# A change to a kernel

A Trainium2 kernel in Tile. Each change is traced through the code before it is run; then its result is given, and at the end why.

## The inputs

From the reference program:

~~~python
D_MODEL = 1024
BATCH = 1
SEQ = 256
DEPTH = 2
GRID_W = 64
CTX_LEN = 256
HEAD_DIM = 64
ATT_HEADS = 8
ATT_KV_HEADS = 2
RWKV_HEADS = 8
NA_HEADS = 8
D_BRANCH = 512
D_KV = ATT_KV_HEADS * HEAD_DIM
DECAY_LORA = 64
ICLR_LORA = 64
GATE_LORA = 128
D_FF = 2816
N_BRANCH = 3
N_MOD = 9
Q_BLOCK = 128
NA_KH_MAX = 8
NA_KW = 16
ROPE_THETA = 10000.0
LN_EPS = 1e-5
RMS_EPS = 1e-6
GN_EPS = 64e-5
ALPHA = (2 * DEPTH) ** 0.25
BETA = (8 * DEPTH) ** -0.25
D_RWKV_IN = 3 * D_BRANCH + 2 * DECAY_LORA + 2 * ICLR_LORA + GATE_LORA
RWKV_SPLITS = (D_BRANCH, 2 * D_BRANCH, 3 * D_BRANCH, 3 * D_BRANCH + 2 * DECAY_LORA, 3 * D_BRANCH + 2 * DECAY_LORA + 2 * ICLR_LORA)
IN_SPLITS = (D_BRANCH, D_BRANCH + D_KV, D_BRANCH + 2 * D_KV, D_BRANCH + 2 * D_KV + D_RWKV_IN, 2 * D_BRANCH + 2 * D_KV + D_RWKV_IN, 3 * D_BRANCH + 2 * D_KV + D_RWKV_IN, 4 * D_BRANCH + 2 * D_KV + D_RWKV_IN)
D_IN = IN_SPLITS[-1] + N_BRANCH * D_MODEL
kernel_name = 'hybrid_gated_mixer_diffusion_block'
~~~

The reference program's inputs, by name, type and shape:

~~~text
x: float32 [1, 256, 1024]
c: float32 [1, 1024]
ctx: float32 [1, 256, 1024]
c_ctx: float32 [1024]
w_ada: float32 [2, 1024, 9216]
b_ada: float32 [2, 9216]
ffn1_wi: float32 [2, 1024, 5632]
ffn1_wo: float32 [2, 2816, 1024]
ffn2_wi: float32 [2, 1024, 5632]
ffn2_wo: float32 [2, 2816, 1024]
ln_g: float32 [2, 3, 1024]
ln_b: float32 [2, 3, 1024]
w_in: float32 [2, 1024, 7296]
att_q_gain: float32 [2, 64]
att_k_gain: float32 [2, 64]
rwkv_mu: float32 [2, 2, 1920]
rwkv_w0: float32 [2, 2, 512]
rwkv_w2: float32 [2, 2, 64, 512]
rwkv_a0: float32 [2, 2, 512]
rwkv_a2: float32 [2, 2, 64, 512]
rwkv_g2: float32 [2, 128, 512]
rwkv_k_k: float32 [2, 512]
rwkv_k_a: float32 [2, 512]
rwkv_r_k: float32 [2, 8, 64]
rwkv_gn_g: float32 [2, 512]
rwkv_gn_b: float32 [2, 512]
na_rpb: float32 [2, 8, 15, 31]
w_branch: float32 [2, 3, 512, 1024]
w_out: float32 [2, 1024, 1024]
~~~

## The kernel

This version passes the check below. Parts that the changes do not touch are left out, as marked.

~~~python
import math
from contextlib import ExitStack, nullcontext
import concourse.bass as bass
import concourse.tile as tile
from concourse import mybir
F32 = mybir.dt.float32
F32R = mybir.dt.float32r
AF = mybir.ActivationFunctionType
ALU = mybir.AluOpType
AX = mybir.AxisListType
PSUM = bass.MemoryType.PSUM
P = 128
D = 1024
KD = 8
SEQ = 256
CTX = 256
NT = SEQ + CTX
FF = 2816
KF = 22
DEPTH = 2
HD = 64
NH = 8
C = 64
NCH = NT // C
GRID_W = 64
# ... lines 26 to 32 left out
LAT = slice(0, SEQ)
CTXS = slice(SEQ, NT)
FULL = slice(0, NT)
# ... lines 36 to 41 left out
ORDER = ([4, 5, 6, 7, 0, 1, 2, 3], [7, 6, 5, 4, 3, 2, 1, 0])
T_Q, T_K, T_V, T_R, T_RK, T_RV, T_WD, T_AD, T_GD, T_NQ, T_NK, T_NV, T_G = (
    0, 4, 5, 6, 10, 14, 18, 19, 20, 21, 25, 29, 33)
class Streams:
    NEAR = 0.3
    def __init__(self, fill, cost):
# ... lines 48 to 53 stand in the diff
            return False
        g = next((g for g in live if self.ready.get(g, 0.0) <= self.t + self.NEAR), None)
        if g is None and self.fill(1):
            self.t += self.cost
            return True
        if g is None:
            g = min(live, key=lambda g: self.ready[g])
        self.t = max(self.t, self.ready.get(g, 0.0))
        try:
            cost, after = next(g)
        except StopIteration:
            self.ready[g] = None
            return True
        self.t += cost
        self.ready[g] = self.t + after
        return True
class Program:
# ... lines 71 to 73 left out
        self.A = A
        self.bgq = []
        self.bgpe = []
    def setup(self, ctx):
        tc, nc, A = self.tc, self.nc, self.A
        self.const = ctx.enter_context(tc.tile_pool(name="const", bufs=1))
        self.pers = ctx.enter_context(tc.tile_pool(name="pers", bufs=8))
        self.wp = ctx.enter_context(tc.tile_pool(name="wp", bufs=2))
        self.aps = ctx.enter_context(tc.tile_pool(name="psa", bufs=2, space=PSUM))
# ... lines 83 to 102 left out
        self.mult = {}
# ... lines 104 to 108 left out
    def bank(self, tag, shape, name):
        if tag == "aux":
            return self.aps.tile(shape, F32, tag=tag, name=name)
        return self.ps.tile(shape, F32, tag=tag, name=name, bufs=self.banks[tag])
    def mixer_consts(self):
# ... lines 114 to 116 left out
        c, nc, A = self.const, self.nc, self.A
# ... lines 118 to 127 left out
        rp = cload("rwp", [P, DEPTH, 9, 4])
# ... lines 129 to 133 left out
        self.wah = c.tile([P, DEPTH, 4, 4], F32, name="wah")
# ... lines 135 to 137 left out
    def ada_blocks(self, l, mods, cb0, ncb):
        nc = self.nc
        st = {}
        n = len(mods)
        def piece(cb, kh, j):
            first, last = kh == 0 and cb == cb0, kh == 1 and cb == cb0 + ncb - 1
            if first and j == 0:
                st["p"] = self.bank("aux", [P, n, 256], "ps_ada")
            raw = self.tmp.tile([P, 4, 256], F32, tag="araw", name="araw", bufs=self.abufs)
# ... lines 147 to 150 left out
            if last and j == n - 1:
                rows = self.tmp.tile([P, n, 256], F32, tag="adarow", name="rows")
                nc.vector.tensor_copy(rows, st["p"])
                p2 = self.bank("aux", [P, n, 2, 4, 2], "ps_ada2")
                kk = slice(2 * cb0, 2 * cb + 2)
# ... lines 156 to 168 left out
    def ada_pieces(self, l, i):
        nc = self.nc
        self.new_mod(l, i)
        st = {}
        def piece(k):
            raw = self.tmp.tile([P, D], F32, tag="araw", name="araw", bufs=2)
# ... lines 175 to 185 left out
        def close():
# ... lines 187 to 190 left out
            rows = st["a"][:, :, 0:256]
# ... lines 192 to 227 left out
    def wload(self, src, n, hold=None):
        nc = self.nc
        raw = self.wp.tile([P, 1024], F32, tag="raw", name="raw", bufs=3)
# ... lines 231 to 243 left out
    def gemm(self, pt, w, xh, xl, first=True, last=True):
# ... lines 245 to 250 left out
    def split(self, hi, lo, src):
        nc = self.nc
        nc.scalar.activation(out=hi, in_=src, func=AF.Copy)
        nc.vector.tensor_tensor(out=lo, in0=src, in1=hi.bitcast(F32), op=ALU.subtract)
# ... lines 255 to 283 left out
    def rstd(self, *args, **kw):
        steps = self.rstd_steps(*args, **kw)
# ... lines 286 to 290 left out
    def rstd_steps(self, sqs, n, cols, scale, eps, tag="aux", after=3.2):
        nc = self.nc
        w = cols.shape[1]
        pt = self.bank(tag, [P, 4, 2], "ps_ss")
# ... lines 295 to 353 left out
        return self.tc.dram_tile([KD, P, NT], F32, name=f"xd{l}_{ln}") if final is None else final
    def make_ready(self, *srcs):
        self.ready = [self.wload(s, 1024) for s in srcs]
    def ffn(self, l, which, halves, nxt_fn, every, final=None, then=()):
# ... lines 358 to 361 left out
        full = slice(halves[0].start, halves[-1].stop)
        with ExitStack() as ctx:
            self.tmp = ctx.enter_context(self.tc.tile_pool(name=f"ft{l}{which}", bufs=2))
# ... lines 365 to 419 left out
            pts = {}
# ... lines 421 to 447 left out
    def start(self, then):
# ... lines 449 to 451 left out
        with ExitStack() as ctx:
            self.tmp = ctx.enter_context(self.tc.tile_pool(name="t0", bufs=2))
# ... lines 454 to 470 left out
                if cb > 0:
                    apply(cb - 1)
            self.make_ready(*then)
            apply(3)
    def proj(self, tile_i, full):
        nc = self.nc
# ... lines 477 to 483 stand in the diff
            for k in range(4):
                c, m = slice(P * k, P * k + P), 4 * h + k
                self.gemm(pt[:, full], [[wh[:, c]], [wl[:, c]]], [self.uh[m][:, full]], [self.ul[m][:, full]],
                          m == 0, m == KD - 1)
                yield cost, 0.0
        return pt
    def transpose4(self, src, dst, n=4):
        nc = self.nc
        pt = self.bank("aux", [P, 4, P], "ps_t")
        for b in range(n):
            nc.tensor.transpose(pt[:, b, :], src[:, P * b:P * b + P], self.ident)
        nc.scalar.activation(out=dst[:, 0:n, :], in_=pt[:, 0:n, :], func=AF.Copy)
    def new_y(self):
        yh = [self.yp.tile([P, NT], F32R, tag="yh", name="yh") for _ in range(4)]
        yl = [self.yp.tile([P, NT], F32R, tag="yl", name="yl") for _ in range(4)]
        return yh, yl
    def attend(self, y, ct, qs, kks, vt, vcol, queries, keys, bias):
        nc = self.nc
        q0, k0, nk = queries.start, keys.start, keys.stop - keys.start
        nkb = nk // P
        po = self.bank("o", [P, SEQ], "ps_o")
        ptss = []
        sums = self.mp.tile([P, 2, 2], F32, tag="sums", name="sums", bufs=4)
        for p in range(2):
            pts = self.mp.tile([P, 4, SEQ], F32, tag="pts", name="pts", bufs=3)
# ... lines 509 to 551 left out
    def bias_tile(self, ct):
        nc = self.nc
        raw = self.mp.tile([P, 12, GRID_W], F32, tag="braw", name="braw", bufs=1)
# ... lines 555 to 559 left out
        bt = self.mp.tile([P, 2, 6 * GRID_W], F32, tag="bias", name="bias", bufs=2)
# ... lines 561 to 563 left out
    def rms(self, i, full, gain):
        nc = self.nc
        n = (full.stop - full.start) // P
        raw = self.fetch(i, full, "raw", 2)
# ... lines 568 to 570 left out
        out = self.mp.tile([P, NT], F32, tag="qk", name="qk", bufs=4)
# ... lines 572 to 618 left out
        for ct in range(4):
# ... lines 620 to 632 left out
    def na(self):
        y, l = self.new_y(), self.l
        def load(ct):
# ... lines 636 to 638 left out
            bias = self.bias_tile(ct)
# ... lines 640 to 643 left out
        for ct in range(4):
            nxt = load(ct + 1) if ct < 3 else None
            q, k, vt, bias = cur
# ... lines 647 to 656 left out
    def merge_pieces(self, z, y, first):
        nc, tok = self.nc, self.tok
        if first:
            self.M = [None] * KD
        st = {}
# ... lines 662 to 678 left out
    def spare_quanta(self):
        nc, tok, l = self.nc, self.tok, self.l
        self.pd = self.tc.dram_tile([57, P, NT], F32, name=f"pd{l}")
        st = {}
# ... lines 683 to 705 left out
        tiles = [(T_K, FULL), (T_V, FULL)] + [(T_Q + c, tok) for c in range(4)]
# ... lines 707 to 709 left out
        tiles = tiles + gates
# ... lines 711 to 715 left out
    def fill(self, n):
        n = min(n, len(self.fq))
        for _ in range(n):
            self.fq.pop(0)()
        return n
    def shift(self, i, full, pt):
        nc, l = self.nc, self.l
        ns = (full.stop - full.start) // SEQ
        yp = self.shp
        out = self.rp.tile([P, NT], F32, tag="sh%d" % (i // 4) if i < 12 else "lora%d" % i, name="sh",
                           bufs=1)
        pv = pt[:, full].rearrange("p (s t) -> p s t", s=ns)
        ov = out[:, full].rearrange("p (s t) -> p s t", s=ns)
        nc.scalar.activation(out=yp[:, 0:ns, 1:SEQ + 1], in_=pv, func=AF.Copy)
        nc.scalar.activation(out=ov, in_=pv, func=AF.Copy, scale=self.c0[:, l, i:i + 1])
        for s in range(2):
            nc.vector.scalar_tensor_tensor(out=ov, in0=yp[:, 0:ns, 2 * s:2 * s + SEQ], scalar=self.mu[:, l, i, s:s + 1],
# ... lines 733 to 739 stand in the diff
        for c in (0, SEQ + 1):
            nc.gpsimd.memset(self.shp[:, :, c:c + 1], 0.0)
        for n, shape in (("marr", [P, 2, P]), ("mlev", [P, 2, C]), ("mblk", [P, 4]), ("center", [P, P])):
            t = self.rp.tile(shape, F32, name="c_" + n, bufs=1)
            nc.sync.dma_start(out=t, in_=self.A[n])
            setattr(self, n, t)
        self.scan0 = self.rp.tile([P, NT], mybir.dt.bfloat16, name="scan0", bufs=1)
        nc.vector.memset(self.scan0, 1.0)
        nc.vector.memset(self.scan0.rearrange("p (j t) -> p j t", t=C)[:, :, 0:1], 0.0)
        first = list(zip((T_WD, T_AD, T_RK, T_RV), ("gm", "ia", "ch", "po")))
        pts = [self.bank(tag, [P, NT], "ps_first") for _, tag in first]
        ws = []
        for i, (t, _) in enumerate(first):
            if i < len(self.ready):
                ws.append(self.ready[i])
                continue
            hold = None
            if i > 1:
                g = [self.lp.tile([P, 4, P], F32, tag="G", name="wG", bufs=12) for _ in range(4)]
                g = [t.rearrange("p j t -> p (j t)").bitcast(F32R) for t in g]
                hold = [g[0:2], g[2:4]]
            ws.append(self.wload(self.A["w_in"][l, t], 1024, hold=hold))
        for h in HALVES:
            for w, pt in zip(ws, pts):
                self.gemm(pt[:, h], w, [u[:, h] for u in self.uh], [u[:, h] for u in self.ul])
        self.wdt = self.shift(T_WD - T_R, FULL, pts[0])
        nc.scalar.activation(out=self.wdt, in_=self.wdt, func=AF.Tanh)
        self.adt = self.shift(T_AD - T_R, FULL, pts[1])
        self.kv0 = pts[2:]
# ... lines 769 to 791 stand in the diff
                    yield 0.0, 0.5
                with self.prio(200):
                    po = self.bank("po", [P, NCH, C], "ps_oo")
                steps = self.chain_steps(sts[ct], po)
# ... lines 796 to 813 stand in the diff
        if pk is None:
            pk = yield from self.proj(T_RK + ct, FULL)
        st["k"] = self.shift(T_RK - T_R + ct, FULL, pk)
        if pv is None:
            yield 0.0, 1.5
            pv = yield from self.proj(T_RV + ct, FULL)
        st["v"] = self.shift(T_RV - T_R + ct, FULL, pv)
        yield 0.0, 1.5
# ... lines 822 to 832 stand in the diff
        sq = self.t()
        nc.scalar.activation(out=sq, in_=k, func=AF.Square, scale=pr[:, 4, ct:ct + 1])
# ... lines 835 to 841 stand in the diff
        for j in range(NCH):
            for p in range(2):
                q = slice(C * (1 - p), C * (1 - p) + C)
                nc.tensor.matmul(pv[q, j, :], v[:, C * j:C * j + C], self.center[:, HD * p:HD * p + HD],
                                 start=True, stop=True)
        for p in range(2):
            o = slice(HD * (1 - p), HD * (1 - p) + HD)
            nc.scalar.activation(out=X[o, 0:4, 0, p, :], in_=pv[o, 4:8, :], func=AF.Copy)
            nc.scalar.activation(out=X[o, 4:8, 0, p, :], in_=pv[o, 0:4, :], func=AF.Copy)
            nc.vector.tensor_copy(X[o, :, 1, p, :], pv[o, ::-1, :])
        yield 1.1, 0.2
        st["X"] = X
        bonus = self.rp.tile([P, NT], F32, tag="bonus", name="bonus", bufs=2)
        nc.vector.scalar_tensor_tensor(out=bonus[:, tok], in0=r[:, tok], scalar=pr[:, 6, ct:ct + 1], in1=k[:, tok],
                                       op0=ALU.mult, op1=ALU.mult)
        pb = self.bank("aux", [P, NT], "ps_bo")
        nc.tensor.matmul(pb[:, tok], self.hdiag, bonus[:, tok], start=True, stop=True)
# ... lines 859 to 884 stand in the diff
            X = sw
            nc.vector.tensor_tensor(out=X, in0=S, in1=sw, op=ALU.subtract)
            last = C - 1
        else:
            X = S
            nc.vector.tensor_tensor(out=ch(X), in0=ch(S)[:, :, C - 1:C].to_broadcast([P, NCH, C]), in1=ch(S),
                                    op=ALU.subtract)
# ... lines 892 to 903 stand in the diff
            jj = slice(4 * jh, 4 * jh + 4)
            nc.vector.scalar_tensor_tensor(out=a[:, :, 0, :], in0=ch(kk)[:, jj], scalar=-1.0, in1=ch(X)[:, jj],
                                           op0=ALU.mult, op1=ALU.mult)
            if need or jh == 0:
                nc.vector.tensor_tensor(out=a[:, :, 1, :], in0=ch(r)[:, jj], in1=ch(Q)[:, jj], op=ALU.mult)
            ar.append(a)
        kt = Q
# ... lines 911 to 926 stand in the diff
            h = slice(HD * p, HD * p + HD)
            pt = self.bank("aux", [P, NCH, C], "ps_kb")
            t = self.lp.tile([P, NCH, C], F32, tag="kb", name="kb", bufs=5)
            for j in range(NCH - p):
                nc.tensor.transpose(pt[:, j, :], flat[h, P * j + C * p:P * j + C * p + P], self.ident[h, h])
            if p == 0:
                nc.scalar.activation(out=t, in_=pt, func=AF.Copy)
            else:
                nc.tensor.matmul(pt[0:C, NCH - 1, :], flat[h, P * NCH - C:P * NCH], self.ident[h, h], start=True,
                                 stop=True)
                nc.tensor.matmul(pt[C:P, NCH - 1, :], flat[h, 0:C], self.ident[h, h], start=True, stop=True)
                nc.scalar.activation(out=t[0:C], in_=pt[0:C], func=AF.Copy)
                nc.scalar.activation(out=t[C:P, 1:NCH, :], in_=pt[C:P, 0:NCH - 1, :], func=AF.Copy)
# ... lines 940 to 948 stand in the diff
        for jh in (1, 0):
            pts = [self.bank("aux", [P, 4, P], f"ps_g{p}") for p in range(2)]
            n = P if 4 * jh < nr else C
            for jj in range(4):
                j = 4 * jh + jj
                for x in range(2):
                    for p in range(2):
                        h = p ^ x
                        rows = slice(HD * p, HD * p + HD)
                        nc.tensor.matmul(pts[p][C * h:C * h + C, jj, 0:n], bk[rows, j, x, :],
                                         ar[jh][rows, jj].rearrange("p a t -> p (a t)")[:, 0:n], start=True, stop=True)
            for p in range(2):
                g = self.lp.tile([P, 4, P], F32, tag="G", name="G", bufs=12)
# ... lines 962 to 1002 stand in the diff
        nc.gpsimd.memset(R.rearrange("p a b -> p (a b)")[:, 0:256:17], 1.0)
        for k in range(15, 0, -1):
            n = 16 - k
            t = tm[:, 0:k * n].rearrange("p (a b) -> p a b", a=k)
            nc.vector.tensor_tensor(out=t, in0=N[:, 0:k, k:k + 1].to_broadcast([P, k, n]),
                                    in1=R[:, k:k + 1, k:16].to_broadcast([P, k, n]), op=ALU.mult)
            nc.vector.tensor_tensor(out=R[:, 0:k, k:16], in0=R[:, 0:k, k:16], in1=t, op=ALU.add)
# ... lines 1010 to 1077 stand in the diff
        X, dirs = st["X"], st["z"]
        units = [(z, p) for z in range(2) for p in range(2)]
        seen = set()
        for s in range(NCH):
            js = [ORDER[z][s] for z in range(2)]
            first = s == 0
            out = [z for z in range(2) if need or js[z] < 4]
            zp = self.bank("ch", [P, 2, C], "ps_z")
            for z, p in units:
                rows = halves[1 - p] if first else slice(0, P)
                nc.tensor.matmul(zp[halves[p], z, :], dirs[z]["G"][p][js[z] // 4][rows, js[z] % 4, 0:C],
                                 X[rows, s, z, p, :], start=True, stop=True)
            zs = self.rp.tile([P, 2, C], F32, tag="zs", name="zs", bufs=1)
            nc.scalar.activation(out=zs, in_=zp, func=AF.Copy)
            if not first:
                for z in out:
                    for p in range(2):
                        h, j = halves[p], js[z]
                        nc.tensor.matmul(po[h, j, :], X[h, s, z, p, :], dirs[z]["ar"][j // 4][h, j % 4, 1, :],
                                         start=p not in seen, stop=False)
# ... lines 1098 to 1115 stand in the diff
                    nc.tensor.matmul(hp[halves[p], z, :], dirs[z]["kb"][p][:, js[z], :], X[:, s, z, p, :],
                                     start=True, stop=True)
                for p in range(2):
                    h = halves[p]
                    if first:
                        nc.vector.tensor_copy(X[h, s + 1, :, p, :], hp[h])
                    else:
                        nc.vector.tensor_tensor(out=X[h, s + 1, :, p, :], in0=hp[h], in1=hq[h], op=ALU.add)
            for z in out:
                for p in range(2):
                    j = js[z]
                    new = p not in seen
# ... lines 1128 to 1139 stand in the diff
        yield 0.0, 1.8
        bc = yield from self.rstd_steps([sq], n, self.hsel, 1.0 / HD, GN_EPS, "po")
        nc.vector.scalar_tensor_tensor(out=os_[:, tok], in0=os_[:, tok], scalar=pr[:, 7, ct:ct + 1], in1=bc,
                                       op0=ALU.mult, op1=ALU.mult)
        nc.vector.scalar_tensor_tensor(out=os_[:, tok], in0=os_[:, tok], scalar=pr[:, 8, ct:ct + 1],
                                       in1=st["bonus"][:, tok], op0=ALU.add, op1=ALU.add)
        yield 1.1, 1.8
# ... lines 1147 to 1153 stand in the diff
        self.l, self.need = l, need
        self.bd = 1
        self.tok = tok = FULL if need else LAT
# ... lines 1157 to 1168 stand in the diff
                self.mp = self.tmp = ctx.enter_context(tc.tile_pool(name=f"m1{l}", bufs=2))
                self.psum(ctx, f"m1{l}", mm=2, s=2, t=1, o=1)
                for n, shape in (("cos", [P, SEQ]), ("sin", [P, SEQ]), ("namask", [P, GRID_W]), ("perm", [P, P])):
                    t = self.mp.tile(shape, F32, name="c_" + n, bufs=1)
                    nc.sync.dma_start(out=t, in_=self.A[n])
                    setattr(self, n, t)
# ... lines 1175 to 1181 stand in the diff
                ya = self.gqa()
                self.bg_all()
                self.fill(max(0, len(self.fq) - 64))
                self.bgq = self.merge_pieces(0, ya, False)
                self.yp = yp[0]
                yn = self.na()
                self.bg_all()
                self.fill(len(self.fq))
                self.bgq = self.merge_pieces(2, yn, False)
                self.bg_all()
            self.tmp = mctx.enter_context(tc.tile_pool(name=f"m3{l}", bufs=2))
            self.psum(mctx, f"m3{l}", mm=4)
            mp = mctx.enter_context(tc.tile_pool(name=f"mh{l}", bufs=KD))
            mh, ml = [[mp.tile([P, NT], F32R, tag=n, name=n) for _ in range(KD)] for n in ("mh", "ml")]
            for h in halves:
                for m in range(KD):
                    self.split(mh[m][:, h], ml[m][:, h], self.M[m][:, h])
# ... lines 1199 to 1233 left out
    def whole(self, out):
# ... lines 1235 to 1237 left out
        for l in range(DEPTH):
            last = l == DEPTH - 1
# ... lines 1240 to 1255 left out
def pack(I):
    import numpy as np
    f = np.float32
    A = {}
# ... lines 1260 to 1278 left out
    rows = [I["rwkv_w0"][:, 0], I["rwkv_w0"][:, 1], I["rwkv_a0"][:, 0], I["rwkv_a0"][:, 1], I["rwkv_k_k"],
# ... lines 1280 to 1297 left out
    half = HD // 2
    inv = (10000.0 ** (-np.arange(0, half, 2, dtype=f) / half)).astype(f)
# ... lines 1300 to 1314 left out
    A["namask"] = np.where(ok, 0.0, NEG).astype(f).reshape(2, P, SEQ)[0, :, 0:GRID_W]
    i = np.arange(C)
    lt = (i[:, None] < i[None, :]).astype(f)
    le = (i[:, None] <= i[None, :]).astype(f)
    marr = np.stack([np.concatenate([lt, le], 1), np.concatenate([lt.T, le.T], 1)], 1)
    A["marr"] = np.concatenate([marr, marr], 0)
# ... lines 1321 to 1328 stand in the diff
def kernel(**inputs):
    import numpy as np
    import concourse.bacc as bacc
    from concourse.bass_utils import run_bass_kernel_spmd
    arrays = pack({k: np.asarray(v) for k, v in inputs.items()})
    nc = bacc.Bacc("TRN2", target_bir_lowering=False, num_devices=1)
# ... lines 1335 to 1342 left out
    return np.ascontiguousarray(y.T).reshape(1, SEQ, D)
~~~

## The check

Each version is built for the chip and then run in the instruction-level simulator with its race detector on. The run must end, and the outputs must be finite and agree with the reference within bounds. A version can fail by a data race, a semaphore race, a deadlock, NaN or inf, wrong values, a read of memory that it has not written, or a refusal by the build. The simulator fills memory that was never written with NaN and refuses most reads of bytes that still belong to an earlier tile. Tile gives a tile its slot at its first write; tiles of one tag take their slots in the order in which the code first writes them, while other ready work may be reordered; a deadlock over slots is found when the kernel is built.

## Change 1, to the kernel above

~~~diff
--- before.py
+++ after.py
@@ -48,6 +48,18 @@
         self.t = 0.0
         self.fill, self.cost = fill, cost
         self.ready = {}
+    def par(self, *gens):
+        ready = {g: self.t for g in gens}
+        while ready:
+            g = min(ready, key=ready.get)
+            try:
+                cost, after = next(g)
+            except StopIteration:
+                del ready[g]
+                continue
+            end = self.t + cost
+            ready[g] = end + after
+            yield cost, max(0.0, min(ready.values()) - end)
     def step(self, streams):
         live = [g for g in streams if self.ready.get(g, 0.0) is not None]
         if not live:
@@ -477,7 +489,7 @@
         pt = self.bank("mm", [P, NT], "ps_p")
         cost = 0.69 if full is FULL else 0.36
         for h in range(2):
-            raw = self.rp.tile([P, NT], F32, tag="praw", name="praw", bufs=2)
+            raw = self.wp.tile([P, 1024], F32, tag="raw", name="raw", bufs=3)[:, 0:NT]
             nc.sync.dma_start(out=raw, in_=self.A["w_in"][self.l, tile_i][:, NT * h:NT * h + NT])
             wh, wl = [self.rp.tile([P, NT], F32R, tag=n, name=n) for n in ("phi", "plo")]
             self.split(wh, wl, raw)
@@ -733,7 +745,7 @@
                                            in1=ov, op0=ALU.mult, op1=ALU.add)
         return out
     def t(self):
-        return self.rp.tile([P, NT], F32, tag="t", name="t", bufs=4)
+        return self.rp.tile([P, NT], F32, tag="t", name="t", bufs=6)
     def rwkv(self):
         nc, l, tok, need = self.nc, self.l, self.tok, self.need
         self.shp = self.rp.tile([P, 2, SEQ + 2], F32, name="shp", bufs=1)
@@ -769,23 +781,40 @@
         self.fq = self.spare_quanta()
         self.fill_to = self.rp, "gm"
         left = 8 * LEFT[l]
-        y = []
+        self.yd = self.tc.dram_tile([4, P, NT], F32, name=f"yd{l}")
         sts = [{} for _ in range(4)]
-        done = {"prep": -1, "chain": -1}
-        mix = Streams(lambda n: len(self.fq) > left and self.fill(n), 0.69 if need else 0.45)
+        done = {"prep": -1, "half": -1, "chain": -1}
+        mix = Streams(lambda n: len(self.fq) > left and self.fill(n), 1.0 if need else 0.75)
+        def heads(ct):
+            yield from self.rwkv_proj(ct, sts[ct])
+            yield from self.rwkv_tokens(ct, sts[ct])
+        def blocks(ct):
+            st = sts[ct]
+            yield from self.blocks16(st)
+            yield from mix.par(*[self.inverse(st, z, ("ia", "aux")[z]) for z in range(2)])
+            done["prep"] = ct
+        def rest(ct):
+            while done["chain"] < ct - 1:
+                yield 0.0, 0.5
+            yield from self.keys(sts[ct]["z"][1])
+            if ct < 3:
+                yield from heads(ct + 1)
         def preps():
             pg = yield from self.proj(T_GD, tok)
             self.gdt = self.shift(T_GD - T_R, tok, pg)
             nc.scalar.activation(out=self.gdt[:, tok], in_=self.gdt[:, tok], func=AF.Tanh, scale=0.5)
             nc.vector.tensor_scalar(out=self.gdt[:, tok], in0=self.gdt[:, tok], scalar1=0.5, scalar2=0.5,
                                     op0=ALU.mult, op1=ALU.add)
+            yield from heads(0)
             for ct in range(4):
-                yield from self.rwkv_proj(ct, sts[ct])
-                while done["chain"] < ct - 2:
+                st = sts[ct]
+                yield from self.rwkv_dirs(ct, st)
+                yield from self.gram(st, 0)
+                yield from self.keys(st["z"][0])
+                while done["half"] < ct - 1:
                     yield 0.0, 0.5
-                yield from self.rwkv_prep(ct, sts[ct])
-                yield from self.inverse(sts[ct]["z"])
-                done["prep"] = ct
+                yield from self.gram(st, 1)
+                yield from mix.par(blocks(ct), rest(ct))
         def chains():
             for ct in range(4):
                 while done["prep"] < ct:
@@ -796,18 +825,19 @@
                 while True:
                     with self.prio(200):
                         try:
-                            said = next(steps)
+                            s, *said = next(steps)
                         except StopIteration:
                             break
+                    if s == NCH // 2:
+                        done["half"] = ct
                     yield said
-                yield from self.rwkv_out(ct, sts[ct], po, y)
+                yield from self.rwkv_out(ct, sts[ct], po)
                 done["chain"] = ct
         streams = [chains(), preps()]
         with self.tc.manual_schedule(engines={mybir.EngineType.PE}):
             while mix.step(streams):
                 pass
         self.fill(len(self.fq) - left)
-        return y
     def rwkv_proj(self, ct, st):
         tok = self.tok
         pk, pv = self.kv0 if ct == 0 else (None, None)
@@ -822,11 +852,11 @@
         pt = yield from self.proj(T_R + ct, tok)
         st["r"] = self.shift(ct, tok, pt)
         yield 0.0, 1.5
-    def rwkv_prep(self, ct, st):
+    def rwkv_tokens(self, ct, st):
         nc, l, tok, need = self.nc, self.l, self.tok, self.need
         pr = self.rwp[:, l]
-        lora = self.rp.tile([P, 2, P], F32, tag="lora", name="lora")
-        nc.sync.dma_start(out=lora, in_=self.A["lora"][l, ct][:, 0:2, :])
+        st["lora"] = self.rp.tile([P, 2, P], F32, tag="lora", name="lora")
+        nc.sync.dma_start(out=st["lora"], in_=self.A["lora"][l, ct][:, 0:2, :])
         g2 = self.rp.tile([P, P], F32, tag="g2", name="g2")
         nc.sync.dma_start(out=g2, in_=self.A["lora"][l, ct][:, 2, :])
         k, v, r = [st[n] for n in "kvr"]
@@ -835,7 +865,7 @@
         bc = yield from self.rstd_steps([sq], 4, self.hsel, 1.0, 1e-12)
         kk = self.rp.tile([P, NT], F32, tag="kk", name="kk", bufs=1)
         nc.vector.scalar_tensor_tensor(out=kk, in0=k, scalar=pr[:, 4, ct:ct + 1], in1=bc, op0=ALU.mult, op1=ALU.mult)
-        st.update(g2=g2)
+        st.update(g2=g2, kk=kk)
         yield 1.1, 0.2
         X = self.lp.tile([P, NCH, 2, 2, C], F32, tag="X", name="X", bufs=2)
         pv = self.bank("aux", [P, NCH, C], "ps_v")
@@ -859,26 +889,33 @@
         nc.vector.tensor_tensor(out=bonus[:, tok], in0=pb[:, tok], in1=v[:, tok], op=ALU.mult)
         st["bonus"] = bonus
         yield 1.1, 0.2
-        st["z"] = []
-        for z in range(2):
-            st["z"].append((yield from self.rwkv_dir(ct, z, r, k, kk, lora)))
-    def rwkv_dir(self, ct, z, r, k, kk, lora):
+    def rwkv_dirs(self, ct, st):
+        nc, l = self.nc, self.l
+        lora = st["lora"]
+        lows = [[], []]
+        first = [self.t() for _ in range(4)]
+        second = [self.t() for _ in range(2)]
+        for i, (x, w) in enumerate(((self.wdt, 0), (self.adt, 2))):
+            pts = [self.bank("aux", [P, NT], "ps_w") for _ in range(2)]
+            for z in range(2):
+                rows = slice(64 * z, 64 * z + 64)
+                nc.tensor.matmul(pts[z], lora[rows, i, :], x[rows, :], start=True, stop=True)
+            for z in range(2):
+                t = first[i] if z == 0 else second[i]
+                nc.scalar.activation(out=t, in_=pts[z], func=AF.Tanh, scale=0.5,
+                                     bias=self.wah[:, l, w + z, ct:ct + 1])
+                lows[z].append(t)
+            yield 2.1, 0.0 if i == 0 else 12.0
+        st["pc"] = self.rp.tile([P, NCH, 2], F32, tag="pc", name="pc", bufs=2)
+        st["z"] = [self.rwkv_dir(ct, z, st, *lows[z], *(first[2:] if z == 0 else [self.t() for _ in range(2)]))
+                   for z in range(2)]
+    def rwkv_dir(self, ct, z, st, sw, ta, S, inv):
         nc, l, tok, need = self.nc, self.l, self.tok, self.need
         pr = self.rwp[:, l]
-        rows = slice(64 * z, 64 * z + 64)
+        r, k, kk = st["r"], st["k"], st["kk"]
         def ch(a):
             return a.rearrange("p (j t) -> p j t", t=C)
-        pw = self.bank("aux", [P, NT], "ps_w")
-        nc.tensor.matmul(pw, lora[rows, 0, :], self.wdt[rows, :], start=True, stop=True)
-        sw = self.t()
-        nc.scalar.activation(out=sw, in_=pw, func=AF.Tanh, scale=0.5, bias=self.wah[:, l, z, ct:ct + 1])
-        yield 1.1, 0.0
-        pa = self.bank("aux", [P, NT], "ps_a")
-        nc.tensor.matmul(pa, lora[rows, 1, :], self.adt[rows, :], start=True, stop=True)
-        ta = self.t()
-        nc.scalar.activation(out=ta, in_=pa, func=AF.Tanh, scale=0.5, bias=self.wah[:, l, 2 + z, ct:ct + 1])
         nc.gpsimd.tensor_scalar(out=sw, in0=sw, scalar1=1.0, scalar2=None, op0=ALU.add)
-        S = self.t()
         nc.vector.tensor_tensor_scan(S, self.scan0, sw, 0.0, ALU.mult, ALU.add)
         if z == 0:
             Q = S
@@ -892,12 +929,17 @@
             Q = sw
             nc.vector.tensor_tensor(out=Q, in0=X, in1=sw, op=ALU.add)
             last = 0
-        inv = self.t()
         nc.scalar.activation(out=inv, in_=Q, func=AF.Exp, scale=-KAPPA, bias=self.lnhalf)
         nc.scalar.activation(out=Q, in_=Q, func=AF.Exp, scale=KAPPA)
         nc.scalar.activation(out=X, in_=X, func=AF.Exp, scale=KAPPA)
-        pc = self.rp.tile([P, NCH], F32, tag="pc", name="pc", bufs=4)
-        nc.vector.tensor_copy(pc, ch(Q)[:, :, last])
+        pc, qe = st["pc"][:, :, z], ch(Q)[:, :, last]
+        pj = self.rp.tile([P, NCH], F32, tag="pj", name="pj", bufs=2)
+        nc.vector.tensor_copy(pj, qe)
+        if z == 0:
+            nc.vector.tensor_copy(pc[:, 0:4], qe[:, 4:8])
+            nc.vector.tensor_copy(pc[:, 4:8], qe[:, 0:4])
+        else:
+            nc.vector.tensor_copy(pc, qe[:, ::-1])
         ar = []
         for jh in range(2):
             a = self.rp.tile([P, 4, 2, C], F32, tag="ar", name="ar", bufs=6)
@@ -911,16 +953,15 @@
         nc.vector.tensor_scalar(out=kt, in0=ta, scalar1=pr[:, 5, ct:ct + 1], scalar2=self.ka2[:, l, ct:ct + 1],
                                 op0=ALU.mult, op1=ALU.add)
         nc.gpsimd.tensor_tensor(out=kt, in0=kt, in1=k, op=ALU.mult)
-        bk = self.rp.tile([P, NCH, 2, C], F32, tag="bk", name="bk", bufs=1)
+        bk = self.rp.tile([P, NCH, 2, C], F32, tag="bk", name="bk", bufs=2)
         nc.vector.tensor_tensor(out=bk[:, :, 1, :], in0=ch(kt), in1=ch(inv), op=ALU.mult)
         bt = ta
         nc.vector.scalar_tensor_tensor(out=bt, in0=ta, scalar=1.0, in1=kk, op0=ALU.add, op1=ALU.mult)
         nc.vector.tensor_tensor(out=bk[:, :, 0, :], in0=ch(bt), in1=ch(inv), op=ALU.mult)
-        yield 1.1, 14.0
-        G = yield from self.gram(z, bk, ar)
-        pcb = pc.unsqueeze(2).to_broadcast([P, NCH, C])
-        for x in range(2):
-            nc.vector.tensor_tensor(out=bk[:, :, x, :], in0=bk[:, :, x, :], in1=pcb, op=ALU.mult)
+        return dict(ar=ar, bk=bk, pj=pj)
+    def keys(self, d):
+        nc = self.nc
+        bk = d["bk"]
         kb = []
         flat = bk.rearrange("p j x t -> p (j x t)")
         for p in range(2):
@@ -940,9 +981,11 @@
                 nc.vector.tensor_copy(t[C:P, 0, :], pt[C:P, NCH - 1, :])
             kb.append(t)
             yield 1.2, 0.2
-        return dict(ar=ar, kb=kb, G=G, pc=pc)
-    def gram(self, z, bk, ar):
-        nc = self.nc
+        d["kb"] = kb
+    def gram(self, st, z):
+        nc = self.nc
+        d = st["z"][z]
+        bk, ar = d["bk"], d["ar"]
         nr = NCH if self.need else NCH // 2
         G = [[None, None], [None, None]]
         m = self.marr[:, z, :].unsqueeze(1)
@@ -962,41 +1005,46 @@
                 nc.vector.tensor_tensor(out=g[:, :, 0:n], in0=pts[p][:, :, 0:n],
                                         in1=m[:, :, 0:n].to_broadcast([P, 4, n]), op=ALU.mult)
                 G[p][jh] = g
-            yield 1.7, 1.6
-        return G
+            if jh == 0:
+                pcb = d["pj"].unsqueeze(2).to_broadcast([P, NCH, C])
+                for x in range(2):
+                    nc.gpsimd.tensor_tensor(out=bk[:, :, x, :], in0=bk[:, :, x, :], in1=pcb, op=ALU.mult)
+            yield 1.2, 1.4
+        d["G"] = G
+        self.block_diagonal(st, z)
     def copy(self, eng, out, in_):
         if eng is self.nc.scalar:
             eng.activation(out=out, in_=in_, func=AF.Copy)
         else:
             eng.tensor_copy(out, in_)
     def it(self):
-        return self.rp.tile([P, NT], F32, tag="it", name="it", bufs=3)
-    def inverse(self, dirs):
-        nc, tc = self.nc, self.tc
-        halves = [slice(0, HD), slice(HD, P)]
-        def ch(a):
-            return a.rearrange("p (j t) -> p j t", t=C)
-        dn = tc.dram_tile([NCH, 2, P, 16], F32, name="dn")
-        dr = tc.dram_tile([2, NCH, 2, P, 16], F32, name="dr")
-        for z in range(2):
-            G = dirs[z]["G"]
-            e = self.it()
-            for p in range(2):
-                h = halves[p]
-                for jh in range(2):
-                    nc.vector.tensor_tensor(
-                        out=ch(e)[h, 4 * jh:4 * jh + 4].rearrange("p j (b t) -> p j b t", b=4),
-                        in0=G[p][jh][h, :, 0:C].rearrange("p j (b t) -> p j b t", b=4),
-                        in1=self.mblk[h].unsqueeze(1).unsqueeze(3).to_broadcast([HD, 4, 4, 16]), op=ALU.mult)
-            if z == 1:
-                e1 = self.it()
-                nc.vector.transpose(e1, e)
-                e = e1
-            ec = self.rp.tile([P, NCH, 16], F32, tag="ec", name="ec", bufs=2)
-            nc.vector.tensor_reduce(out=ec, in_=e.rearrange("p (j b t) -> p j t b", j=NCH, b=4), axis=AX.X, op=ALU.add)
-            nc.sync.dma_start(out=dn[:, z].rearrange("j g t -> g j t"), in_=ec)
+        return self.rp.tile([P, NT], F32, tag="it", name="it", bufs=4)
+    def block_diagonal(self, st, z):
+        nc = self.nc
+        G = st["z"][z]["G"]
+        if z == 0:
+            st["dn"] = self.tc.dram_tile([NCH, 2, P, 16], F32, name="dn")
+        e = self.it()
+        for p in range(2):
+            h = slice(HD * p, HD * p + HD)
+            for jh in range(2):
+                nc.vector.tensor_tensor(
+                    out=e.rearrange("p (j t) -> p j t", t=C)[h, 4 * jh:4 * jh + 4].rearrange(
+                        "p j (b t) -> p j b t", b=4),
+                    in0=G[p][jh][h, :, 0:C].rearrange("p j (b t) -> p j b t", b=4),
+                    in1=self.mblk[h].unsqueeze(1).unsqueeze(3).to_broadcast([HD, 4, 4, 16]), op=ALU.mult)
+        if z == 1:
+            e1 = self.it()
+            nc.vector.transpose(e1, e)
+            e = e1
+        ec = self.rp.tile([P, NCH, 16], F32, tag="ec", name="ec", bufs=2)
+        nc.vector.tensor_reduce(out=ec, in_=e.rearrange("p (j b t) -> p j t b", j=NCH, b=4), axis=AX.X, op=ALU.add)
+        nc.sync.dma_start(out=st["dn"][:, z].rearrange("j g t -> g j t"), in_=ec)
+    def blocks16(self, st):
+        nc = self.nc
+        st["dr"] = dr = self.tc.dram_tile([2, NCH, 2, P, 16], F32, name="dr")
         N = self.rp.tile([P, 16, 16], F32, tag="N", name="N", bufs=1)
-        nc.sync.dma_start(out=N, in_=dn.rearrange("j z (g s) t -> (j z g) (s t)", s=16))
+        nc.sync.dma_start(out=N, in_=st["dn"].rearrange("j z (g s) t -> (j z g) (s t)", s=16))
         R = self.rp.tile([P, 16, 16], F32, tag="R", name="R", bufs=1)
         tm = self.rp.tile([P, 64], F32, tag="tm", name="tm", bufs=1)
         nc.gpsimd.memset(R, 0.0)
@@ -1010,68 +1058,67 @@
         nc.vector.tensor_copy(N, R.rearrange("p s t -> p t s"))
         for i, t in ((0, R), (1, N)):
             nc.sync.dma_start(out=dr[i].rearrange("j z (g s) t -> (j z g) (s t)", s=16), in_=t)
-        yield 0.0, 20.0
-        for z in range(2):
-            d = dirs[z]
-            G = d["G"]
-            full = []
-            for tag, i, bufs in (("W", z, 4), ("T", 1 - z, 1)):
-                c = self.rp.tile([P, NCH, 16], F32, tag="ec", name="cc", bufs=2)
-                nc.sync.dma_start(out=c, in_=dr[i, :, z].rearrange("j g t -> g j t"))
-                t = self.rp.tile([P, NCH, C], F32, tag=tag, name=tag, bufs=bufs) if tag == "W" else ch(self.it())
-                nc.vector.tensor_tensor(
-                    out=t.rearrange("p j (b t) -> p j b t", b=4),
-                    in0=c.unsqueeze(2).to_broadcast([P, NCH, 4, 16]),
-                    in1=self.mblk.unsqueeze(1).unsqueeze(3).to_broadcast([P, NCH, 4, 16]), op=ALU.mult)
-                full.append(t)
-            W, T = full
-            lt = ch(self.it())
+        yield 0.0, 23.0
+    def inverse(self, st, z, tag):
+        nc = self.nc
+        halves = [slice(0, HD), slice(HD, P)]
+        d, dr = st["z"][z], st["dr"]
+        G = d["G"]
+        def ch(a):
+            return a.rearrange("p (j t) -> p j t", t=C)
+        full = []
+        for name, i, bufs in (("T", 1 - z, 1), ("W", z, 4)):
+            c = self.rp.tile([P, NCH, 16], F32, tag="ec", name="cc", bufs=2)
+            nc.sync.dma_start(out=c, in_=dr[i, :, z].rearrange("j g t -> g j t"))
+            t = self.rp.tile([P, NCH, C], F32, tag=name, name=name, bufs=bufs) if name == "W" else ch(self.it())
+            nc.vector.tensor_tensor(
+                out=t.rearrange("p j (b t) -> p j b t", b=4),
+                in0=c.unsqueeze(2).to_broadcast([P, NCH, 4, 16]),
+                in1=self.mblk.unsqueeze(1).unsqueeze(3).to_broadcast([P, NCH, 4, 16]), op=ALU.mult)
+            full.append(t)
+        T, W = full
+        def mm(name, a, b):
+            pt = self.bank(tag, [P, NCH, C], name)
+            for j in range(NCH):
+                for p, h in enumerate(halves):
+                    nc.tensor.matmul(pt[h, j, :], a(p, h, j), b[h, j, :], start=True, stop=True)
+            return pt
+        px = mm("ps_x", lambda p, h, j: G[p][j // 4][h, j % 4, 0:C], T)
+        X = ch(self.it())
+        nc.vector.tensor_tensor(out=X, in0=px, in1=self.mlev[:, z, :].unsqueeze(1).to_broadcast([P, NCH, C]),
+                                op=ALU.mult)
+        yield 1.15, 1.1
+        pt = mm("ps_it", lambda p, h, j: W[h, j, :], X)
+        nc.vector.tensor_tensor(out=T, in0=T, in1=pt, op=ALU.add)
+        yield 1.15, 0.0
+        pw = mm("ps_iw", lambda p, h, j: X[h, j, :], W)
+        nc.vector.tensor_tensor(out=W, in0=W, in1=pw, op=ALU.add)
+        yield 1.15, 1.1
+        a, b = [slice(32 * i, 32 * i + 32) for i in (z, 1 - z)]
+        def rows(p, blk):
+            return slice(HD * p + blk.start, HD * p + blk.stop)
+        px = self.bank(tag, [P, NCH, 32], "ps_x2")
+        for j in range(NCH):
+            for p in range(2):
+                nc.tensor.matmul(px[rows(p, b), j, :], G[p][j // 4][rows(p, a), j % 4, b], T[rows(p, a), j, a],
+                                 start=True, stop=True)
+        X = self.it()[:, 0:NCH * 32].rearrange("p (j t) -> p j t", t=32)
+        for p, eng in ((0, nc.scalar), (1, nc.vector)):
+            self.copy(eng, X[rows(p, b)], px[rows(p, b)])
+        yield 0.8, 1.0
+        pw = self.bank(tag, [P, NCH, 32], "ps_w2")
+        for j in range(NCH):
+            for p in range(2):
+                nc.tensor.matmul(pw[rows(p, a), j, :], X[rows(p, b), j, :], W[rows(p, b), j, b],
+                                 start=True, stop=True)
+        for p, eng in ((0, nc.scalar), (1, nc.vector)):
+            self.copy(eng, W[rows(p, a), :, b], pw[rows(p, a)])
+        d["W"] = W
+        for jh in (1, 0):
             for p in range(2):
                 h = halves[p]
-                for jh in range(2):
-                    nc.vector.tensor_tensor(out=lt[h, 4 * jh:4 * jh + 4], in0=G[p][jh][h, :, 0:C],
-                                            in1=self.mlev[h, z, :].unsqueeze(1).to_broadcast([HD, 4, C]), op=ALU.mult)
-            def mm(name, a, b):
-                pt = self.bank("ia", [P, NCH, C], name)
-                for j in range(NCH):
-                    for h in halves:
-                        nc.tensor.matmul(pt[h, j, :], a[h, j, :], b[h, j, :], start=True, stop=True)
-                return pt
-            px = mm("ps_x", lt, T)
-            X = ch(self.it())
-            nc.scalar.activation(out=X, in_=px, func=AF.Copy)
-            yield 1.15, 1.0
-            pt = mm("ps_it", W, X)
-            nc.vector.tensor_tensor(out=T, in0=T, in1=pt, op=ALU.add)
-            yield 1.15, 1.1
-            pw = mm("ps_iw", X, W)
-            nc.vector.tensor_tensor(out=W, in0=W, in1=pw, op=ALU.add)
-            yield 1.15, 1.1
-            a, b = [slice(32 * i, 32 * i + 32) for i in (z, 1 - z)]
-            def rows(p, blk):
-                return slice(HD * p + blk.start, HD * p + blk.stop)
-            px = self.bank("ia", [P, NCH, 32], "ps_x2")
-            for j in range(NCH):
-                for p in range(2):
-                    nc.tensor.matmul(px[rows(p, b), j, :], G[p][j // 4][rows(p, a), j % 4, b], T[rows(p, a), j, a],
-                                     start=True, stop=True)
-            X = self.it()[:, 0:NCH * 32].rearrange("p (j t) -> p j t", t=32)
-            for p, eng in ((0, nc.scalar), (1, nc.vector)):
-                self.copy(eng, X[rows(p, b)], px[rows(p, b)])
-            yield 0.8, 1.0
-            pw = self.bank("ia", [P, NCH, 32], "ps_w2")
-            for j in range(NCH):
-                for p in range(2):
-                    nc.tensor.matmul(pw[rows(p, a), j, :], X[rows(p, b), j, :], W[rows(p, b), j, b],
-                                     start=True, stop=True)
-            for p, eng in ((0, nc.scalar), (1, nc.vector)):
-                self.copy(eng, W[rows(p, a), :, b], pw[rows(p, a)])
-            d["W"] = W
-            for jh in (1, 0):
-                for p in range(2):
-                    h = halves[p]
-                    self.copy(nc.scalar, G[p][jh][h, :, 0:C], d["ar"][jh][h, :, 0, :])
-            yield 0.8, 1.0
+                self.copy(nc.scalar, G[p][jh][h, :, 0:C], d["ar"][jh][h, :, 0, :])
+        yield 0.8, 1.0
     def chain_steps(self, st, po):
         nc, need = self.nc, self.need
         halves = [slice(0, HD), slice(HD, P)]
@@ -1098,18 +1145,18 @@
                         seen.add(p)
                 if s < NCH - 1:
                     hq = self.rp.tile([P, 2, C], F32, tag="hq", name="hq", bufs=1)
-                    for z, p in units:
-                        nc.vector.tensor_scalar(out=hq[halves[p], z, :], in0=X[halves[p], s, z, p, :],
-                                                scalar1=dirs[z]["pc"][halves[p], js[z]:js[z] + 1], scalar2=None,
-                                                op0=ALU.mult)
-            yield (0.45, 0.8) if first else (0.9, 0.4)
+                    for h in halves:
+                        nc.vector.tensor_tensor(
+                            out=hq[h], in0=X[h, s, :, halves.index(h), :],
+                            in1=st["pc"][h, s, :].unsqueeze(2).to_broadcast([HD, 2, C]), op=ALU.mult)
+            yield (s, 0.45, 0.8) if first else (s, 0.9, 0.4)
             up = self.bank("ch", [P, 2, C], "ps_u")
             for z, p in units:
                 h = halves[p]
                 nc.tensor.matmul(up[h, z, :], dirs[z]["W"][h, js[z], :], zs[h, z, :], start=True, stop=True)
             nc.scalar.activation(out=X[halves[0], s, :, 0, :], in_=up[halves[0]], func=AF.Copy)
             nc.vector.tensor_copy(X[halves[1], s, :, 1, :], up[halves[1]])
-            yield 0.45, 0.9
+            yield s, 0.45, 0.9
             if s < NCH - 1:
                 hp = self.bank("ch", [P, 2, C], "ps_h")
                 for z, p in units:
@@ -1128,12 +1175,12 @@
                     seen.add(p)
                     nc.tensor.matmul(po[halves[p], j, :], X[:, s, z, p, :], dirs[z]["G"][p][j // 4][:, j % 4, C:P],
                                      start=new, stop=(s == NCH - 1 and z == 1))
-            yield (0.9, 1.0) if out else (0.45, 1.4)
-    def rwkv_out(self, ct, st, po, y):
+            yield (s, 0.9, 1.0) if out else (s, 0.45, 1.4)
+    def rwkv_out(self, ct, st, po):
         nc, l, tok = self.nc, self.l, self.tok
         pr = self.rwp[:, l]
         n = (tok.stop - tok.start) // P
-        os_ = self.yp.tile([P, NT], F32, tag="yf", name="yf")
+        os_ = self.rp.tile([P, NT], F32, tag="yf", name="yf", bufs=1)
         nc.scalar.activation(out=os_[:, tok], in_=po.rearrange("p j t -> p (j t)")[:, tok], func=AF.Copy)
         sq = self.rp.tile([P, NT], F32, tag="fg", name="osq", bufs=1)
         nc.scalar.activation(out=sq[:, tok], in_=os_[:, tok], func=AF.Square)
@@ -1147,7 +1194,7 @@
         pg = self.bank("po", [P, NT], "ps_gg")
         nc.tensor.matmul(pg[:, tok], st["g2"], self.gdt[:, tok], start=True, stop=True)
         nc.vector.tensor_tensor(out=os_[:, tok], in0=os_[:, tok], in1=pg[:, tok], op=ALU.mult)
-        y.append(os_)
+        nc.sync.dma_start(out=self.yd[ct][:, tok], in_=os_[:, tok])
         yield 1.05 if self.need else 0.5, 0.0
     def mixer(self, l, need, nxt_fn, then):
         nc, tc = self.nc, self.tc
@@ -1157,12 +1204,11 @@
         halves = HALVES if need else [LAT]
         self.mixer_consts()
         with ExitStack() as mctx:
-            self.yp = mctx.enter_context(tc.tile_pool(name=f"yr{l}", bufs=4))
             with ExitStack() as ctx:
                 self.lp = ctx.enter_context(tc.tile_pool(name=f"m2l{l}", bufs=2))
                 self.rp = self.tmp = ctx.enter_context(tc.tile_pool(name=f"m2{l}", bufs=2))
                 self.psum(ctx, f"m2{l}", mm=1, gm=2, ia=1, ch=1, po=1)
-                yf = self.rwkv()
+                self.rwkv()
             self.zp = mctx.enter_context(tc.tile_pool(name=f"mz{l}", bufs=KD))
             with ExitStack() as ctx:
                 yp = [ctx.enter_context(tc.tile_pool(name=f"y{n}{l}", bufs=4)) for n in "rn"]
@@ -1175,7 +1221,9 @@
                 self.yp = yp[0]
                 yr = self.new_y()
                 for ct in range(4):
-                    self.split(yr[0][ct][:, tok], yr[1][ct][:, tok], yf[ct][:, tok])
+                    yf = self.mp.tile([P, NT], F32, tag="qk", name="yf", bufs=4)
+                    nc.sync.dma_start(out=yf[:, tok], in_=self.yd[ct][:, tok])
+                    self.split(yr[0][ct][:, tok], yr[1][ct][:, tok], yf[:, tok])
                 self.bgq = self.merge_pieces(1, yr, True)
                 self.fill_to = self.mp, "mm"
                 self.yp = yp[1]
@@ -1321,8 +1369,8 @@
     mlev = np.zeros((C, 2, C), f)
     same = (i[:, None] // 32) == (i[None, :] // 32)
     up = same & ((i[:, None] // 16) % 2 == 0) & ((i[None, :] // 16) % 2 == 1)
-    mlev[:, 0] = up
-    mlev[:, 1] = up.T
+    mlev[:, 0] = up.T
+    mlev[:, 1] = up
     A["mlev"] = np.concatenate([mlev, mlev], 0)
     A["mblk"] = np.tile(np.repeat(np.eye(4, dtype=f), 16, 0), (2, 1))
     return {k: np.ascontiguousarray(v, dtype=f) for k, v in A.items()}
~~~

### Trace

1. The diff, in order.
- `Streams.par`: merges generators by their ready time.
- `proj`: `praw` (`rp`) becomes tag `raw` in `wp`, bufs 3, columns 0:512.
- `t()`: bufs 4 to 6.
- `rwkv`: DRAM `yd`, `done["half"]`, and new closures `heads`, `blocks`, `rest`.
- `rwkv_tokens` / `rwkv_dirs` / `rwkv_dir`: both directions are now made together; `pc` is [P,8,2] in step order, `pj` is new, `bk` has 2 slots.
- `keys` split from `gram`; the `bk` scaling moves to gpsimd.
- `block_diagonal`, `blocks16`, `inverse(st, z, tag)`: banks `ia` and `aux`, `it` 4 slots, mask on the product; `mlev` swapped.
- `chain_steps`: `hq` by broadcast, yields carry `s`.
- `rwkv_out` / `mixer`: `yf` goes through `yd`; the `yr` pool is gone.

2. `par` and the yields. Each child yields (cost, after), and `par` yields a pair. All three yields of `chain_steps` now carry `s`; `s, *said = next(steps)` leaves a two-element list for `step` to unpack. `rwkv_dir` has lost every yield and is called as a plain function. The polling ends: `rest(ct)` needs chain ct-1, whose `done["prep"]` was set before `preps` reached ct. No endless build loop.

3. Values. Old: px[m,n] = sum over k of G[k,m]·mask[k,m]·T[k,n], with T block diagonal in blocks of 16. A block of px at (bm,bn) uses only G at (bn,bm), so masking the product needs mask[bn,bm], the transpose. `mlev[:, 0] = up.T` and `mlev[:, 1] = up` match. For `pc`, z=0 visits 4..7,0..3, and the two half copies give that; z=1 visits 7..0, and `qe[:, ::-1]` gives that. `pj` keeps block order for scaling `bk`. In `hq`, X[h,s,:,p,:] is [64,2,64] and `pc` broadcasts to the same shape; both inputs start at the same partition. Closed.

4. Operands. `nc.gpsimd.tensor_tensor` on `bk` and `pj` touches SBUF only, as the Trainium skill's PSUM page requires of GpSimd. The new vector multiply by `mlev` has one PSUM input, `px`. Legal.

5. Space, per partition: `t` +4 KiB, `it` +2, `bk` +4, `yf` +2; `praw` -4, `yr` pool -8. About zero; the total cannot be formed.

6. `t`: eight tiles for six slots. First writes go sw0, sw1, ta0, ta1, S0, inv0, then S1 and inv1. The last two need z=0 tiles, which end with z=0's `ar` and `bk` writes. `bk` of ct reuses the two of ct-1, whose last readers (`keys` of z=1 in `rest(ct-1)`) are emitted earlier. Closed.

7. `ar`: 6 slots, four per ct. Chain ct-1 holds up to four; z=0 of ct takes two and z=1 needs two more. Steps s=0..3 visit j in 4..7 for both z, so the two jh=1 tiles are finished once s=3 is emitted. `gram(st, 1)` waits for `half`, set at the s=4 yield. 4+2, then two released: exact.

8. `G`: 12 slots. 8 for ct-1 and 4 for ct z=0; after half, the four jh=1 tiles (2 z, 2 p) are free for z=1. `W`: 4 slots; chain ct-2 is over before ct's inverse. `X`, `bonus`, `g2`: `heads(ct+1)` runs after chain ct-1. Closed.

9. `it`: two inverses hold T0, X0, T1, X1, all four slots. The later 32-wide X can take the slot of T or X of its own z; both are last read by PE work emitted before it. Closed.

10. `kb`: `tag="kb", name="kb", bufs=5`, unchanged. Four per ct. Which are free when `keys(st["z"][0])` of ct=1 runs? Chain 0 reads `dirs[z]["kb"][p][:, js[z], :]` for s=0..6, all four tiles at every step, so none is free before the s=6 `ps_h` matmuls. ct=1 p=0 takes slot 5; p=1 is a sixth tile. Its transposes fill an `aux` bank, and the copies `t[0:C]`, `t[C:P, ...]` that would empty that bank wait for a slot. That `aux` bank stays taken until s=6.

11. What follows on PE? After `keys`, `while done["half"] < ct - 1` lets `gram(st, 1)` out from s=4 on. It asks for `pts = [self.bank("aux", ...) for p in range(2)]`, two banks at once, and `aps` has `bufs=2`. One is held by step 10. PE is under `manual_schedule(engines={PE})`, so its instructions keep the emitted order. If gram 1 is emitted before s=6, its first matmul into the second bank waits for the `kb` copy, the copy waits for s=6, and s=6 sits behind that matmul on PE. Reordering on ScalarE or VectorE cannot help.

12. Is it emitted before s=6? Take layer 0, ct=0 to 1, `par` starting at 0. `rest(0)` does not wait. `keys` takes 2.8; three `proj` at 8 × 0.69 = 5.5 each plus three waits of 1.5 end near 25; the norm and three 1.1 pieces follow. `blocks` resumes at 23 and its two inverses cost 10.1 together. Both children end near 38 to 42, so chain 0 starts at about the end of `par`, T, or a few µs before.

13. From T: `rwkv_dirs` 2.1, 2.1+12, gram 0 twice 2.6, `keys` twice 1.4, so gram 1 is due near T+24 plus contention. A chain step is 0.9+0.4+0.45+0.9+0.9+1.0 = 4.55, nearer 5.2 with quanta of 1.0 filling waits. s=4 falls near 20, s=6's `ps_h` near 30 to 34. Gram 1 falls around s=5, before it. Norm costs are in left-out lines, so the margin is an estimate of some µs.

14. Was the old order safe with 5? There, after `inverse`, ct=1 still did three `proj`, the token work, and a 14.0 wait before z=0's keys, more than 50 µs against a chain of about 36. The slack came from that, and moving `heads` earlier removes it. For ct≥2, `rest(ct-1)` waits for chain ct-2 before its keys and heads, so chain ct-1 gets well ahead; ct=1 is the exposed one.

15. The remaining DRAM paths: `yd` is written and read on `tok` only; `dn` and `dr` are written before being read. No fault.

16. Weighed: values, shapes and other tags hold. The one fault is the sixth `kb` tile keeping an `aux` bank while gram 1 needs both, ahead of the chain on an in-order PE. It depends on the estimated emission order, which favours it. The forecast is a slot deadlock, found at build.

Verdict before the run: it deadlocks (chance of passing: 36 in 100).

### Result

The version deadlocked.

~~~text
DeadlockException: Deadlock detected!
Tile g2_5682 (needed by I-5683, InstDMACopy from kernel.py::861) is waiting for a slot of tag 'g2' (without tag= or offset=, a tile's tag is its name) of pool 'm20' (bufs=2); all of that tag's slots are held by g2_3726, g2_4355.
Tile R_6133 (needed by I-6135, InstMemset from kernel.py::1050) is waiting for a slot of tag 'R' (without tag= or offset=, a tile's tag is its name) of pool 'm20' (bufs=1); all of that tag's slots are held by R_5004.
Tile phi_5439 (needed by I-5441, InstActivation from kernel.py::265) is waiting for a slot of tag 'phi' (without tag= or offset=, a tile's tag is its name) of pool 'm20' (bufs=2); all of that tag's slots are held by phi_5185, phi_5293.
Tile kb_4862 (needed by I-4872, InstActivation from kernel.py::979) is waiting for a slot of tag 'kb' (without tag= or offset=, a tile's tag is its name) of pool 'm2l0' (bufs=5); all of that tag's slots are held by kb_3976, kb_3987, kb_4119, kb_4130, kb_4844.
Tile ps_g1_4887 (needed by I-4889, InstMatmult from kernel.py::1001) is waiting for a slot of tag 'aux' of pool 'psa' (bufs=2); all of that tag's slots are held by ps_g0_4886, ps_kb_4861.
Tile raw_5608 (needed by I-5609, InstDMACopy from kernel.py::493) is waiting for a slot of tag 'raw' (without tag= or offset=, a tile's tag is its name) of pool 'wp' (bufs=3); all of that tag's slots are held by raw_5437, raw_5481, raw_5558.
If the tiles on a line above must be live at the same time, raise bufs= for their tag or give some of them another tag.
  line 1385, in kernel: with tile.TileContext(nc) as tc, ExitStack() as ctx:
~~~

## Trying a fix

Steps 10 to 12 found it: kb_4862 is the sixth tile for bufs=5, so ps_kb_4861 keeps one aux bank beside ps_g0_4886, and ps_g1_4887 stalls PE ahead of chain 0. The z=0 keys must wait for the previous chain, as z=1's already do, which costs no SBUF.

~~~diff
--- before.py
+++ after.py
@@ -793,9 +793,12 @@
             yield from self.blocks16(st)
             yield from mix.par(*[self.inverse(st, z, ("ia", "aux")[z]) for z in range(2)])
+            while "kb" not in st["z"][1]:
+                yield 0.0, 0.5
             done["prep"] = ct
         def rest(ct):
             while done["chain"] < ct - 1:
                 yield 0.0, 0.5
-            yield from self.keys(sts[ct]["z"][1])
+            for z in range(2):
+                yield from self.keys(sts[ct]["z"][z])
             if ct < 3:
                 yield from heads(ct + 1)
@@ -811,5 +814,4 @@
                 yield from self.rwkv_dirs(ct, st)
                 yield from self.gram(st, 0)
-                yield from self.keys(st["z"][0])
                 while done["half"] < ct - 1:
                     yield 0.0, 0.5
~~~

All four kb tiles of a ct now follow every reader of the previous chain, so five slots suffice and no kb copy holds an aux bank across unemitted chain work. The scaled bk tiles live longer, but their next writers come after par. The new wait keeps a chain from reading kb before it exists, and it ends because rest progresses. The remaining risk is another deadlock in the left-out norm or fill lines, or a value fault. Chance of passing: 77 in 100.

The patched version passed the check.

The run confirms that the reordered version builds and passes; it was not run on a chip. The patch cures the slot cycle but orders more than needed: z=0's `keys` give up their overlap with the previous chain, although the first had a slot. The "must wait" is too strong: `bufs=6` for `kb`, at 2 KiB more per partition, is another place to mend by the count of slots, but the total of SBUF cannot be formed from the printed lines. The wait on `"kb"` was not tested alone.

## Why change 1 failed

Two rules decide the case: a slot is free only after the last use of its tile, and PE under `manual_schedule` keeps the emitted order. The message names the full slots and the stalled instructions; the order on PE is read from the code and agrees with it. A copy that lacks a slot therefore also keeps the PSUM bank that it should empty.

Before the change `kb` had five slots too. It was likely protected by `rwkv_proj`, the token work and `yield 1.1, 14.0` before the keys of ct=1, which let chain 0 pass s=6.

On a chip. The build stops while the instructions are being ordered, so no program exists and nothing reaches a chip.

The trace in hindsight. The forecast was right, and steps 10 and 11 decided it. Recounted: 2.1 + 2.1 + 12 + 5.2 + 2.8 = 24.2 to gram 1; 4.55 per chain step, so s=6's `ps_h` comes near 30. Steps 12 to 14 rest on estimates, with norm costs in left-out lines; the message settles the order for ct=1. Step 14's view that ct=1 is the exposed one was not tested for ct≥2 in the failing version, and the patched version makes the keys of each later ct wait for the previous chain. The trace did not ask what makes `d["kb"]` of z=1 exist before the chain of its ct reads it: in the failing version `blocks` sets `done["prep"]` without waiting for `rest`, so only the estimated times order the two. The run did not report this, and the wait on `"kb"` in the patch makes the order certain.

To carry over. When work is moved ahead of a chain on an engine with fixed order, count the tiles live at the new place for each tag, and check that a copy waiting for a slot does not hold a PSUM bank that the next matmuls need.
